# A change to a kernel

A Trainium2 kernel in raw Bass. Each change is traced through the code before it is run; then its result is given, and at the end why.

## The inputs

From the reference program:

~~~python
D_MODEL = 1024
BATCH = 1
SEQ = 256
DEPTH = 1
HEAD_DIM = 64
NSA_HEADS = 8
NSA_GROUPS = 2
NSA_REP = NSA_HEADS // NSA_GROUPS
CMP_BLOCK = 32
CMP_STRIDE = 16
CMP_HIDDEN = 256
SEL_BLOCK = 64
SEL_TOPK = 16
NSA_WINDOW = 512
NSA_QBLOCK = 128
SWA_HEADS = 8
SWA_KV_HEADS = 2
SWA_REP = SWA_HEADS // SWA_KV_HEADS
SWA_WINDOW = 128
SWA_QBLOCK = 128
D_FF = 4 * D_MODEL
NUM_BUCKETS = 32
MAX_DISTANCE = 1024
N_BIAS_HEADS = NSA_HEADS + SWA_HEADS
RMS_EPS = 1e-6
NSA_Q_DIM = NSA_HEADS * HEAD_DIM
NSA_KV_DIM = NSA_GROUPS * HEAD_DIM
SWA_Q_DIM = SWA_HEADS * HEAD_DIM
SWA_KV_DIM = SWA_KV_HEADS * HEAD_DIM
IN_SIZES = (NSA_Q_DIM,) + (NSA_KV_DIM,) * 6 + (3 * NSA_HEADS, SWA_Q_DIM, SWA_KV_DIM, SWA_KV_DIM, D_MODEL, D_MODEL)
IN_DIM = int(sum(IN_SIZES))
IN_OFFSETS = tuple(int(o) for o in np.cumsum(IN_SIZES)[:-1])
EPS = 1e-6
POOL_WINDOWS = (2, 4, 8, 16)
POOL_GROUPS = 4
POOL_WIDTH = D_MODEL // 2
POOL_GROUP_DIM = POOL_WIDTH // POOL_GROUPS
DN_HEADS = 8
CONV_WIDTH = 4
def setup_inputs(seed=0):
    out = dict(first_inputs(seed))
    for name, value in second_inputs(seed + 1).items():
        if name != "x":
            out[name + "_2"] = value
    return out
def setup_inputs(seed=0):
    import zlib
    import numpy as np
    out = dict(_drawn_inputs(seed))
    spreads = {}
    factors = {'attn_sinks': 6.288, 'dn_norm_w_2': 4.043, 'ffn_norm_w_2': 2.957}
    for name, (base, spread) in spreads.items():
        noise = np.random.default_rng([zlib.crc32(name.encode()), seed]).standard_normal(out[name].shape)
        drawn = base * np.exp(spread * noise) if base else spread * noise
        out[name] = jnp.asarray(drawn.astype(out[name].dtype))
    for name, factor in factors.items():
        out[name] = (out[name] * factor).astype(out[name].dtype)
    return out
~~~

## The kernel

This version passes the check below. Parts that the changes do not touch are left out, as marked.

~~~python
import concourse.bass as bass
from concourse import mybir
from contextlib import ExitStack
T = 256
D = 1024
UNITS = 457
class Sem:
    def __init__(self, handle):
        self.handle = handle
        self.value = 0
    def add(self, n):
        self.value += n
        return (self, self.value)
class Lane:
# ... lines 15 to 29 left out
    def do(self, fn, after=(), signal=True):
        self.wait(*after)
        if not signal:
# ... lines 33 to 55 left out
        return self.do(lambda e: e.reciprocal(out, in_), after)
    def memset(self, out, v, *after):
        return self.do(lambda e: e.memset(out, v), after)
    def reduce(self, out, in_, op, *after):
        return self.do(lambda e: e.tensor_reduce(out, in_, mybir.AxisListType.X, op), after)
class Act(Lane):
    def act(self, out, in_, func, *after, **kw):
        return self.do(lambda e: e.activation(out, in_, func, **kw), after)
class Pe(Lane):
    def mm(self, out, lhsT, rhs, start, stop, *after, signal=False):
        return self.do(lambda e: e.matmul(out, lhsT, rhs, start=start, stop=stop, skip_group_check=True),
                       after, signal)
    def tr(self, out, in_, ident, *after, signal=False):
        return self.do(lambda e: e.transpose(out, in_, ident), after, signal)
def program(nc, I, out, tap=None):
    F32 = mybir.dt.float32
    F32R = mybir.dt.float32r
    U32 = mybir.dt.uint32
    ALU = mybir.AluOpType
    AF = mybir.ActivationFunctionType
    RR, RW = 4, 3
    LS = RW - 1
    LD = LS + RR
    ctx = ExitStack()
    with ctx:
        sb = lambda name, shape, dt: ctx.enter_context(nc.sbuf_tensor(name, shape, dt))
        sem = lambda name: Sem(ctx.enter_context(nc.semaphore(name)))
        pe, act, dve, pool, sp = Pe(sem("pe")), Act(sem("act")), Vec(sem("dve")), Vec(sem("pool")), Lane(sem("sp"))
        if tap:
            _state["pool"], _state["lanes"] = pool, (pe, act, dve, pool, sp)
        big = sb("big", [128, 32768], F32)
        XH = sb("xh", [128, 8, T], F32R)
        XL = sb("xl", [128, 8, T], F32R)
        GH = sb("gh", [128, 8, T], F32R)
        GL = sb("gl", [128, 8, T], F32R)
        raw = sb("raw", [128, RR, 1024], F32)
        WH = sb("wh", [128, RW, 1024], F32R)
        WL = sb("wl", [128, RW, 1024], F32R)
        ident = sb("ident", [128, 128], F32)
        ones = sb("ones", [128, 128], F32)
        misc = sb("misc", [128, 1412], F32)
        ET = misc[:, 0:512].rearrange("p (n t) -> p n t", n=2)
        GATE = misc[:, 512:768]
        IOTA = misc[:, 768:896]
        RS2 = misc[:, 896:900]
        RS4 = misc[:, 900:902]
        VG = [misc[:, 900:1028], misc[:, 1028:1156], ones[:, :], ident[:, :]]
        TG = misc[:, 1156:1412]
        cols = sb("cols", [128, I["cols"].shape[1]], F32)
        banks = [ctx.enter_context(nc.psum_tensor(f"bank{i}", [128, 512], F32)) for i in range(8)]
        idle = [[] for _ in range(8)]
        class Arena:
            def __init__(self, at, end):
                self.at, self.end = at, end
            def take(self, n, m=None):
                a = big[:, self.at:self.at + n]
                self.at += n
                assert self.at <= self.end, (self.at, self.end)
                return a if m is None else a.rearrange("p (a b) -> p a b", b=m)
        def take_bank(i):
            free = idle[i]
            assert free is not None, f"bank {i} is in use"
            idle[i] = None
            return banks[i], free
        def quad(x):
            return x[:, :].rearrange("p (a b) -> p a b", b=128)
        def flat(x):
            return x.rearrange("p a b -> p (a b)")
        s_const = sem("const")
        s_ident = sem("ident")
        c_ready = sp.dma(cols[:, :], I["cols"], s_const)
        ones_ready = dve.memset(ones[:, :], 1.0)
        act.act(misc[:, 0:1], ones[:, 0:1], AF.Copy, ones_ready)
        COL = {}
        n = 0
        for name, w in (("mix_pre", 8), ("mix_post", 8), ("mlp_pre", 8), ("mlp_post", 8), ("mix2", 8), ("ffn", 8),
                        ("pool_scale", 4), ("conv", 96), ("dn", 1), ("eps", 1), ("mhalf", 1), ("bd", 8), ("atanh", 10)):
            COL[name] = cols[:, n:n + w]
            n += w
        EPS = COL["eps"]
        MHALF = COL["mhalf"]
        EPS_ = 1e-6
        BD = COL["bd"]
        def keep_warm(out, n):
            for _ in range(n):
                pe.mm(out, ones[:, :], ones[:, :], True, True, ones_ready)
        class Stream:
            def __init__(self):
                self.used = self.cut = self.got = 0
                self.ahead = LS
                self.share = 0
                self.early = [sem("early0"), sem("early1")]
                self.load_sem = [sem(f"load{i}") for i in range(RR)]
                self.load, self.hi, self.lo, self.done = {}, {}, {}, {}
            def fetch(self, upto):
                while self.got < min(upto, UNITS) and (self.got < RR or self.got - RR in self.lo):
                    v = self.got
                    self.load[v] = []
                    for w in self.cuts(v):
                        s = self.load_sem[v % RR] if w.stop == 1024 else self.early[v]
                        self.load[v].append(sp.dma(raw[:, v % RR, w], I["wst"][v][:, w], s, self.lo.get(v - RR)))
                    self.got += 1
            def split(self, upto):
                while self.cut < min(upto, UNITS) and (self.cut < RW or self.cut - RW in self.done):
                    v = self.cut
                    w_free = self.done.get(v - RW)
                    self.hi[v], self.lo[v] = [], []
                    for n, w in enumerate(self.cuts(v)):
                        x, h = raw[:, v % RR, w], WH[:, v % RW, w]
                        self.hi[v].append(act.act(h, x, AF.Copy, self.load[v][n], w_free))
                        own = w.stop - w.start - self.share
                        for lane, c in ((dve, slice(0, own)), (pool, slice(own, own + self.share))):
                            if c.start < c.stop:
                                self.lo[v].append(lane.tt(WL[:, v % RW, w][:, c], x[:, c], h[:, c].bitcast(F32),
                                                          ALU.subtract, self.load[v][n], self.hi[v][n], w_free))
                    self.cut += 1
            def cuts(self, v):
                return [slice(0, 512), slice(512, 1024)] if v < 2 else [slice(0, 1024)]
            def take(self):
                v = self.used
                self.used += 1
                self.fetch(v + LD + 1)
                self.split(v + self.ahead + 1)
                self.fetch(v + LD + 1)
                assert v < self.cut
                self.v = v
                return v, WH[:, v % RW, :], WL[:, v % RW, :], self.hi[v], self.lo[v]
        st = Stream()
        sides = []
        soon = []
        pending = []
        turns = [1]
        mains = [[0, 1, 2], 0]
        current = [None]
        place = [0]
        def tick():
            place[0] += 1
            for s in list(sides):
                if next(s, "end") == "end":
                    sides.remove(s)
        def later(n, fn):
            soon.append([n, fn])
        def flush():
            while pending:
                pending.pop(0)()
        def run_soon():
            for job in soon:
                job[0] -= 1
            while soon and soon[0][0] <= 0:
                soon.pop(0)[1]()
        def unit(parts, evac, hooks=None, at=0, hold=False):
            n = place[0] = 0
            if at == 0 and not hold:
                run_soon()
                flush()
            for _ in parts:
                n += 1
                if hooks and n in hooks:
                    hooks[n]()
                if n == at:
                    run_soon()
                    flush()
                if n <= turns[0]:
                    tick()
            for _ in range(n, turns[0]):
                tick()
            if not hold:
                flush()
            pending.append(evac)
# ... lines 225 to 242 left out
        def products(outs, free, x, ready, nk=8, k0=0, first=True, last=True, end=None):
            v, wh, wl, h_ok, l_ok = st.take()
            groups = len(outs)
            for g, o in enumerate(outs):
                for k in range(nk):
# ... lines 248 to 253 left out
                    t = pe.mm(o, b, xh, False, last and k == nk - 1, l_ok, signal=k == nk - 1 and g == groups - 1)
# ... lines 255 to 258 left out
        def two_products(oa, ob, free, x, ready, end):
            two = [(o, st.take()) for o in (oa, ob)]
            for k in range(8):
                xh, xl = x(k)
                c = slice(k * 128, k * 128 + 128)
                for o, (v, wh, wl, h_ok, l_ok) in two:
# ... lines 265 to 268 left out
                    t = pe.mm(o, wl[:, c], xh, False, k == 7, l_ok, signal=k == 7)
# ... lines 270 to 274 left out
        def tile(evac, x, ready, **kw):
            i = main_bank()
            b, free = take_bank(i)
            end = {}
            def ev():
                idle[i] = [evac(b[:, 0:T], end["t"])]
            unit(products([b[:, 0:T]], free, x, ready, end=end), ev, **kw)
        def scaled_by(stat, name):
            def spread():
                tok[name] = stat.into(RSB)
            return {"hooks": {1: stat.sums, 4: spread}, "at": 4}
        def tiles(evacs, x, ready, pair=True, stat=None, name=None):
            kw = scaled_by(stat, name) if stat else {}
            if pair:
                ia, ib = main_bank(), main_bank()
                (ba, fa), (bb, fb) = take_bank(ia), take_bank(ib)
                end = []
                def ev():
                    idle[ia] = [evacs[0](ba[:, 0:T], end[0])]
                    idle[ib] = [evacs[1](bb[:, 0:T], end[1])]
# ... lines 295 to 303 left out
        class Stat:
            def __init__(self, bank, n, *free, lane=None, ring=None, alone=1):
                self.alone, self.own = alone, []
                self.ring = ring or [SQ[:, i, :] for i in range(SQN)]
                self.bank, self.n, self.free, self.c = bank, n, list(free), 0
# ... lines 309 to 325 left out
            def sums(self, scale=None):
                b, free = take_bank(self.bank)
                for tile in range(2):
                    ts = slice(128 * tile, 128 * tile + 128)
                    o = b[:, tile:tile + 1]
                    pe.mm(o, ACC[:, ts], ones[:, 0:1], True, False, free, self.sum, ones_ready)
                    for n, (s, a) in enumerate(self.own):
                        t = pe.mm(o, s[:, ts], ones[:, 0:1], False, n == len(self.own) - 1, a,
                                  signal=n == len(self.own) - 1)
# ... lines 335 to 341 left out
            def spread(self):
                b = banks[self.bank]
                for tile in range(2):
                    t = pe.mm(b[:, T + 128 * tile:T + 128 * tile + 128],
                              RS2[:, 2 + tile:3 + tile].broadcast_to([128, 128]), ident[:, :], True, True, self.t,
                              tok["ident"], signal=True)
                return b[:, T:2 * T], t
            def into(self, dst, *after):
                rs, t = self.spread()
                a = act.act(dst, rs, AF.Copy, t, *after)
                idle[self.bank] = [a]
# ... lines 353 to 358 left out
        SQ = A.take(SQN * T, T)
        TMP = A.take(1024, T)
# ... lines 361 to 366 left out
        def scaled_side(gain, rs_name, name, free, last=None, pace=1):
# ... lines 368 to 372 left out
            for c in range(9):
# ... lines 374 to 381 left out
                for _ in range(pace):
# ... lines 383 to 428 left out
        S = [A.take(512, T) for i in range(NS_)]
# ... lines 430 to 442 left out
        stat = Stat(7, 8, ring=[SQ[:, i, :] for i in range(3)] + [TMP[:, i, :] for i in range(4)])
# ... lines 444 to 455 left out
        for c in range(8):
            stat.add(H[:, c, :], x_ok[c])
        def bias_side():
            VB = flat(QS)[0:16, 0:384]
            b, free = take_bank(6)
            t = pe.mm(b[0:16, 0:384], RELB, ONEH, True, True, free, bias_ok, signal=True)
            t = dve.tt(VB, b[0:16, 0:384], BMASK, ALU.add, t, bias_ok)
            idle[6] = [t]
# ... lines 464 to 497 left out
        def compress_side():
# ... lines 499 to 511 left out
            b, free = take_bank(7)
            for i, (w, x, which, ok) in enumerate(((W1K, CX, "w1k", "xkc"), (W1V, CV, "w1v", "xvc"))):
                for j in range(16):
                    while (which, j // 4) not in tok:
                        yield
                    t = pe.mm(b[0:30, T * i:T * i + T], x[:, j, :], w[:, j, :], j == 0, j == 15, free, tok[ok],
                              tok[which, j // 4], signal=j == 15)
# ... lines 519 to 525 left out
            for i in range(4):
                t = pe.tr(b[:, 32 * i:32 * i + 30], HTM[:, 128 * i:128 * i + 128], ident[0:30, 0:30], t, tok["ident"],
                          signal=i == 3)
# ... lines 529 to 531 left out
            for i in range(2):
                k = pe.mm(b[:, 128:158], W2K[:, i, :], HID[:, i, :], i == 0, i == 1, t, l1_ok, signal=True)
            for i in range(2):
                v = pe.mm(b[0:30, 160:224], HID[:, 2 + i, :], W2V[:, i, :], i == 0, i == 1, signal=True)
# ... lines 536 to 539 left out
            v = pe.mm(b[:, 256:320], SEL, VCS, True, True, v, signal=True)
# ... lines 541 to 544 left out
            idle[7] = [t, tok["kct"]]
        o_ok = [None, None]
        def compressed_side():
# ... lines 548 to 550 left out
            for tile in range(2):
# ... lines 552 to 554 left out
                for g in range(2):
                    bank, free = take_bank(6 + g)
                    r = slice(64 * g, 64 * g + 64)
                    sc = bank[:, 0:64].rearrange("p (a b) -> p a b", b=16)[:, :, 0:15]
                    for c in range(4):
                        t = pe.mm(sc[:, c, :], QN[r, c, ts], KCT[r, 15 * g:15 * g + 15], True, True, free,
                                  tok["kct"], tok[f"qn{c}"], signal=c == 3)
                    masked[g] = dve.tt(SC[:, tile, :, :].rearrange("p (c g) n -> p g c n", g=2)[:, g, :, 0:15], sc,
                                       m[:, :, 0:15].broadcast_to([128, 4, 15]), ALU.add, t)
                    idle[6 + g] = [masked[g]]
# ... lines 565 to 578 left out
            for tile in range(2):
                b, free = take_bank(6 + tile)
                t = pe.tr(b[:, 0:128], SC[:, tile, :, :].rearrange("p a b -> p (a b)"), ident[:, :], t1[tile],
                          pad_ok, tok["ident"], free, signal=True)
                done.append(act.act(PCT[tile], b[:, 0:128], AF.Copy, t, tok["w1"]))
            yield
            for tile in range(2):
                b = banks[6 + tile]
                t = pe.mm(b[:, :], PCT[tile], BDV.rearrange("p a b -> p (a b)"), True, True, done[tile], tok["bdv"],
                          signal=True)
                done[tile] = dve.tt(OA[:, tile, :, :], b[:, :].rearrange("p (a b) -> p a b", b=64),
                                    ST[:, tile, 3, :, None].broadcast_to([128, 8, 64]), ALU.mult, t, sc_ok[tile])
                idle[6 + tile] = [done[tile]]
# ... lines 592 to 601 left out
        def a_scores(s):
            tile, kind, c, g, heads, q, k, v, n, run = geometry(s)
            b, free = take_bank(3 + s % 2)
            r = slice(64 * g, 64 * g + 64)
            for i in range(2):
                cc = c // 2 * 2 + i
                t = pe.mm(b[:, T * i:T * i + n], q[r, cc, 128 * tile:128 * tile + 128], k[r, 0:n], True, True, free,
                          tok[("qn", "qn", "qs")[kind] + str(cc)], tok[("ks", "kw", "kk")[kind]], signal=i == 1)
            exps[s] = t
        def a_bias(s):
            tile, kind, c, g, heads, q, k, v, n, run = geometry(s)
            b = banks[3 + s % 2]
# ... lines 614 to 619 left out
            idle[3 + s % 2] = [t]
# ... lines 621 to 627 left out
        def a_transpose(s):
            tile, kind, c, g, heads, q, k, v, n, run = geometry(s)
            i = (5, 2)[s % 2]
            b, free = take_bank(i)
            for m in range(2 * (tile + 1)):
                t = pe.tr(b[:, 128 * m:128 * m + 128], S[s % NS_][:, m // (tile + 1), 128 * (m % (tile + 1)):
                                                                 128 * (m % (tile + 1)) + 128],
                          ident[:, :], free, exps[s], tok["ident"], signal=m == 2 * tile + 1)
            freed[s] = t
            pts[s] = t
        def a_evac(s):
            tile = steps[s][0]
            i = (5, 2)[s % 2]
            w = 256 * (tile + 1)
            t = act.act(PTS[s % NP_][:, 0:w], banks[i][:, 0:w], AF.Copy, pts[s], pv.get(s - NP_), tok["w1"])
            idle[i] = [t]
            pts[s] = t
        def a_values(s):
            tile, kind, c, g, heads, q, k, v, n, run = geometry(s)
            nb = tile + 1
            i = 6 + run % 2
            free = None
            if c == 0:
                _, free = take_bank(i)
            for m, h in enumerate(heads):
                for j in range(nb):
                    t = pe.mm(banks[i][:, 64 * h:64 * h + 64], PTS[s % NP_][:, (m * nb + j) * 128:(m * nb + j) * 128 + 128],
                              V[:, j, v:v + 64], j == 0, j == nb - 1, free, pts[s], tok["v"],
                              signal=m == 1 and j == nb - 1)
            pv[s] = t
        def a_finish(s):
            tile, kind, c, g, heads, q, k, v, n, run = geometry(s)
            if c < 3:
                return
            i = 6 + run % 2
            r = ST[:, tile, 4 + kind, :]
            if kind == 2:
                e = dve.tt(W8[:, tile, :], NM[:, run, :], NS, ALU.subtract, exps[s])
                e = act.act(W8[:, tile, :], W8[:, tile, :], AF.Exp, e)
                e = dve.tt(SUM[:, run, :], SUM[:, run, :], W8[:, tile, :], ALU.add, e)
                e = dve.recip(r, SUM[:, run, :], e)
            else:
                e = dve.recip(r, SUM[:, run, :], exps[s])
                e = dve.tt(r, r, GS[:, tile, 8 + 8 * kind:16 + 8 * kind], ALU.mult, e, tok["gs"])
            o = banks[i][:, :].rearrange("p (a b) -> p a b", b=64)
            sc = r[:, :, None].broadcast_to([128, 8, 64])
            if kind == 2:
                o_ok[1] = dve.tt(OB[:, tile, :, :], o, sc, ALU.mult, pv[s], e)
                idle[i] = [o_ok[1]]
            else:
                t = dve.tt(TMPO, o, sc, ALU.mult, pv[s], e, o_ok[0])
                idle[i] = [t]
                o_ok[0] = dve.tt(OA[:, tile, :, :], OA[:, tile, :, :], TMPO, ALU.add, t)
                if kind == 0:
                    return
            later(1, lambda: to_features((OA, OB)[kind // 2], 4 * (kind // 2), tile, o_ok[kind // 2], i))
        up_in = {}
        def to_features(src, chunk0, tile, ok, i):
            b, free = take_bank(i)
            for c in range(4):
                t = pe.tr(b[:, 128 * c:128 * c + 128], src[:, tile, 2 * c:2 * c + 2, :].rearrange("p a b -> p (a b)"),
                          ident[:, :], free, ok, signal=c == 3)
            ps = b[:, :].rearrange("p (a b) -> p a b", b=128)
            ts = slice(128 * tile, 128 * tile + 128)
            r = split_into(GH[:, chunk0:chunk0 + 4, ts], GL[:, chunk0:chunk0 + 4, ts], ps, t)
            idle[i] = list(r)
            for c in range(4):
                up_in.setdefault(chunk0 + c, []).extend(r)
        turn_list = []
        s = 0
        while s < len(steps):
            m = 2 if steps[s][0] == 0 else 1
            turn_list.append(list(range(s, s + m)))
            s += m
        stages = [[a_scores], [a_bias], [a_exp], [a_transpose], [a_evac], [a_values], [a_finish]]
        spread = ((4, 5), (2, 3), (1,), (6, 0))
        def attention_side():
            while "qn3" not in tok or "kw" not in tok or "bt" not in tok:
                yield
            n = len(turn_list)
            for turn in range(n + len(stages) - 1):
                while (turn >= 3 and "v" not in tok) or (turn >= 5 and "oc" not in tok) or (turn >= 12 and "qs3" not in tok):
                    yield
                for ks in spread:
                    for k in ks:
                        if 0 <= turn - k < n:
                            for s in turn_list[turn - k]:
                                stages[k][0](s)
                    yield
            tok["attn"] = True
        keep_warm(banks[7][:, 0:128], 8)
        turns[0] = 4
        sides.append(bias_side())
        tiles([ev_kc(KC2, "kc"), ev_kc(VC2, "vc"), ev_scale(KS, "ks", "rs1"), ev_scale(KW, "kw", "rs1")]
              + [ev_scale(QN[:, c, :], f"qn{c}", "rs1") for c in range(2)], xs, X, stat=stat, name="rs1")
        sides.append(compress_side())
        sides.append(compressed_side())
        for c in range(2, 4):
            tile(ev_scale(QN[:, c, :], f"qn{c}", "rs1"), xs, X)
        sides.append(attention_side())
        st.share = 448
        mains[:] = [[0, 1], 1]
        i0, i1 = 2, 0
        (b0, f0), (b1, f1) = take_bank(i0), take_bank(i1)
        half_rs = dve.ts(HRS, RS2[:, 2:4], 0.5, None, ALU.mult, None, stat.t)
        for u in range(4):
            def parts(u=u):
                v, wh, wl, h_ok, l_ok = st.take()
                for kk in range(2):
                    k = 2 * u + kk
                    w = slice(512 * kk, 512 * kk + 512)
                    for b, f, ts in ((b0, f0, slice(0, 128)), (b1, f1, slice(128, 256))):
                        pe.mm(b[:, :], XH[:, k, ts], wh[:, w], k == 0, False, f if u == 0 else None, h_ok, X[k])
                        pe.mm(b[:, :], XL[:, k, ts], wh[:, w], False, False)
                        t = pe.mm(b[:, :], XH[:, k, ts], wl[:, w], False, k == 7, l_ok, signal=kk == 1)
                        yield
                st.done[v] = tok["tm"] = t
            def ev(u=u):
                if u < 3:
                    return
                r = []
                for tile, (b, i) in enumerate(((b0, i0), (b1, i1))):
                    r += [act.act(V[:, tile, :], b[:, 0:384], AF.Copy, tok["tm"], stat.t, scale=RS2[:, 2 + tile:3 + tile]),
                          act.act(GT[:, tile, :], b[:, 384:408], AF.Tanh, tok["tm"], half_rs,
                                  scale=HRS[:, tile:tile + 1])]
                    idle[i] = r[-2:]
                tok["gs"] = dve.ts(GS, GT, 1.0, 0.5, ALU.add, ALU.mult, r)
                tok["v"] = r
            unit(parts(), ev)
        def ev_gate(dst, name):
            def f(ps, t):
                r = dve.tt(dst, ps, RSB, ALU.mult, t)
                def tanh():
                    tok[name] = act.act(dst, dst, AF.Tanh, r, scale=0.5)
                later(1, tanh)
                return r
            return f
        tile(ev_scale(KK, "kk", "rs1"), xs, X)
        for c in range(4):
            tile(ev_scale(QS[:, c, :], f"qs{c}", "rs1", "vb"), xs, X)
        for c in range(8):
            tile(ev_gate(SA[:, c, :], f"ga{c}"), xs, X)
        for c in range(8):
            tile(ev_gate(SB[:, c, :], f"gb{c}"), xs, X)
        flush()
        tok["x_read"] = st.done[st.v]
        settle()
        while soon:
            run_soon()
        if tap:
            tap("KCT", KCT, tok["kct"])
            tap("OA", OA, o_ok)
            tap("OB", OB, o_ok)
            tap("SA", SA, tok["ga7"])
        st.share = 0
        turns[0] = 1
        mains[:] = [[0, 1, 2], 0]
        Y = QN_QS
        YA, YB_ = flat(TMP[:, 0:2, :]), flat(TMP[:, 2:4, :])
        y_ok = {}
        hold = {}
        def up_pair(i):
            ends = [{}, {}]
            ids = [main_bank(), main_bank()]
            bs = [take_bank(j) for j in ids]
            for n, (gate, chunk0, name) in enumerate(((SA, 0, "ga"), (SB, 4, "gb"))):
                b, free = bs[n]
                def ev(n=n, gate=gate, name=name, b=b):
                    g = flat(gate[:, 2 * i:2 * i + 2, :])
                    a = dve.stt((YA, YB_)[n], g, 1.0, b[:, :], ALU.add, ALU.mult, ends[n]["t"],
                                [tok[name + str(c)] for c in (2 * i, 2 * i + 1)], hold.get("y"))
                    idle[ids[n]] = [a]
                    if n == 0:
                        hold["a"] = a
                        return
                    src = flat(SA[:, 2 * i:2 * i + 2, :])
                    s = dve.tt(src, YA, YB_, ALU.add, a, hold["a"])
                    hold["y"] = s
                    def parts_of_y():
                        h = act.act(flat(XH[:, 2 * i:2 * i + 2, :]), src, AF.Copy, s, tok["x_read"], scale=0.5)
                        l = dve.stt(flat(XL[:, 2 * i:2 * i + 2, :]), src, 0.5,
                                    flat(XH[:, 2 * i:2 * i + 2, :]).bitcast(F32), ALU.mult, ALU.subtract, h,
                                    tok["x_read"])
                        y_ok[2 * i] = y_ok[2 * i + 1] = [h, l]
                    later(1, parts_of_y)
                unit(products([b[:, 0:T], b[:, T:2 * T]], free, gs, up_in, nk=4, k0=chunk0, end=ends[n]), ev)
        for i in range(4):
            up_pair(i)
        g_free = st.done[st.v]
        flush()
        run_soon()
        if tap:
            tap("Y", XH[:, :, :].bitcast(F32), list(y_ok.values()))
        stat = Stat(7, 8)
        def ev_y(c):
            def f(ps, t):
                stat.add(ps, t)
                return act.act(Y[:, c, :], ps, AF.Copy, t)
            return f
        y_end = {}
        def turn(y, gain, gain_next, x_free, soon_=True, scale=None):
# ... lines 829 to 836 stand in the diff
                if c < 8:
                    m[c] = dve.stt(y[:, c, :], y[:, c, :], gain[:, c:c + 1], rs, ALU.mult, ALU.mult, t,
                                   y_end.get(c // 2))
                    a[c] = (pool if c else dve).tt(H[:, c, :], H[:, c, :], y[:, c, :], ALU.add, m[c])
                if c:
                    got[c - 1] = unscaled(c - 1, gain_next, a[c - 1], x_free)
            idle[old.bank] = [m[7]]
            def squares():
                for c in range(8):
                    stat.add(H[:, c, :], a[c])
                    yield
                tok["squares"] = True
            if soon_:
                list(squares())
            else:
                sides.append(squares())
            return got, list(a.values())
        tiles([ev_y(c) for c in range(8)], xs, y_ok)
        flush()
        X, h_ok = turn(Y, COL["mix_post"], COL["mlp_pre"], st.done[st.v], soon_=False)
        if tap:
            tap("H1", H, h_ok)
        A = Arena(BASE, 32768)
        QKV = A.take(24 * T, T)
        Q, K, VF = QKV[:, 0:8, :], QKV[:, 8:16, :], QKV[:, 16:24, :]
        SZ = A.take(2048, T)
        GA, GB = A.take(2048, T), A.take(2048, T)
        XA = A.take(1024, T)
        KB = A.take(2048, T)
        DC = A.take(2048, 128)
        LT = A.take(2048, 128)
        TT_AT = A.at
        TT = A.take(2048, 128)
        VB = A.take(2048, 128)
        KD = A.take(1024, 128)
        CT = [A.take(T) for _ in range(3)]
        SM = Arena(A.at, 32768)
        TRI, SUF, NEGM = SM.take(128), SM.take(128), SM.take(128)
        LM = SM.take(384, 128)
        BAW, BAWH, BAWL = SM.take(128), GH[:, 7, 0:128], GL[:, 7, 0:128]
        PW = SM.take(512, 128)
        ALOG, DTB = SM.take(8), SM.take(8)
        B2, G2, E2, U2, V2, NGC, EGC, ESF, RQ, RK, BRK, SS, BE = (SM.take(16, 8) for _ in range(13))
        W2 = SM.take(32, 16)
        INV = SM.take(68, 17)
        R16 = SM.take(64).rearrange("p (g k c) -> p g k c", g=4, k=2)
        T0 = flat(KB).rearrange("p (a b) -> p a b", b=128)
        VN = flat(VF).rearrange("p (a b) -> p a b", b=128)
        BAT = CT[2][0:16, :]
        s_l2 = sem("l2")
        for a, b in ((TRI, I["tri"]), (SUF, I["suf"]), (NEGM, I["negm"]), (LM, I["lmask"]), (BAW, I["baw"]),
                     (ALOG, I["alog"]), (DTB, I["dtb"]), (PW, I["poolw"]), (INV, I["inv"])):
            l2_ok = sp.dma(a, b, s_l2, hold["y"], [t for v in y_ok.values() for t in v])
        hid_ok, hid_free = {}, {}
        HT = [TMP[:, i, :] for i in range(3)]
        ht_free = [None] * 3
        def ev_hidden(n):
            def f(ps, t):
                ht = HT[n % 3]
                e = act.act(ht, ps, AF.Relu, t, ht_free[n % 3], hold.get("y"))
                r = dve.tt(ht, ht, ht, ALU.mult, e)
                later(1, lambda: rest(n, ht, r))
                return e
            return f
        def rest(n, ht, r):
            free = [hid_free.get(n - 8), g_free]
            a = act.act(GH[:, n % 8, :], ht, AF.Copy, r, *free)
            b = dve.tt(GL[:, n % 8, :], ht, GH[:, n % 8, :].bitcast(F32), ALU.subtract, a, *free)
            ht_free[n % 3] = b
            hid_ok[n % 8] = [a, b]
        f_end = [{} for _ in range(4)]
        f_stat = []
        def evac_f(i):
            b = banks[3 + i]
            s = [f_stat[0].add(b[:, T * c:T * c + T], f_end[i]["t"]) for c in range(2)]
            y_end[i] = dve.tt(Y[:, 2 * i:2 * i + 2, :], b[:, :].rearrange("p (a b) -> p a b", b=T),
                              RSA[:, None, :].broadcast_to([128, 2, T]), ALU.mult, s, tok["rs2"])
            idle[3 + i] = [y_end[i]]
        def mlp_out(q):
            for i in range(4):
                b, free = take_bank(3 + i) if q == 0 else (banks[3 + i], None)
# ... lines 918 to 929 left out
        def rs2_side():
            stat.sums()
            yield
            yield
            tok["rs2"] = dve.tt(RSA, RSB, RSB, ALU.mult, stat.into(RSB))
            r = dve.tt(RS4, RS2[:, 2:4], RS2[:, 2:4], ALU.mult, stat.t)
# ... lines 936 to 946 left out
        f_stat.append(Stat(7, 8, stat.used, ht_free, ring=[SQ[:, i, :] for i in range(3)] + [TMP[:, i, :] for i in range(4)],
                           alone=2))
        stat = f_stat[0]
# ... lines 950 to 957 left out
        def side_bank():
            n = 3 + side_at[0] % 4
            side_at[0] += 1
            b, free = take_bank(n)
            return n, b, free
        def quads(lhs, rhs, *after, tr=False):
            n, b, free = side_bank()
            for j in range(4):
                if tr:
                    t = pe.tr(quad(b)[:, j, :], lhs(j), ident[:, :], free, *after, signal=j == 3)
                else:
                    t = pe.mm(quad(b)[:, j, :], lhs(j), rhs(j), True, True, free, *after, signal=j == 3)
# ... lines 970 to 982 left out
        tile(ev_xa(3), xs, X, **scaled_by(stat, "rs3"))
        b7, f7 = take_bank(7)
        def beta_parts():
            for k in range(8):
# ... lines 987 to 989 left out
                tok["ba"] = pe.mm(b7[0:16, 0:T], BAWL[:, w], XH[:, k, :], False, k == 7, signal=k == 7)
# ... lines 991 to 994 left out
        def gates_side():
            t = dve.tt(BAT, b7[0:16, 0:T], RSB[0:16, :], ALU.mult, tok["ba"], tok["rs3"])
            for _ in range(3):
                yield
            for tile in range(2):
                t = pe.tr(b7[:, T + 16 * tile:T + 16 * tile + 16], BAT[:, 128 * tile:128 * tile + 128],
                          ident[0:16, 0:16], t, signal=True)
# ... lines 1002 to 1034 left out
            for _ in range(13):
                yield
            for tile in range(2):
                pe.mm(b7[:, 8 * tile:8 * tile + 8], TRI, G2[:, tile, :], True, True, g)
                d = pe.mm(b7[:, 16 + 8 * tile:24 + 8 * tile], SUF, G2[:, tile, :], True, True, signal=True)
# ... lines 1040 to 1047 left out
            idle[7] = [n, y]
            yield
            for i in range(6):
# ... lines 1051 to 1053 left out
                if 0 < i < 5:
                    n, b, t = tok[f"dm{i - 1}"]
                    t = dve.tt(DC[:, 4 * i - 4:4 * i, :], quad(b), NEGM[:, None, :].broadcast_to([128, 4, 128]), ALU.subtract, t)
                    idle[n] = [t]
# ... lines 1058 to 1097 left out
        def step(n, mm, evac, lag=1):
# ... lines 1099 to 1101 left out
            def second():
                k, b, t = got["x"]
                idle[k] = evac(b, t)
# ... lines 1105 to 1108 left out
        def four_sums(n):
            k, b, free = side_bank()
            for h in range(4):
                for tile in range(2):
                    t = pe.mm(b[:, 4 * tile + h:4 * tile + h + 1], SQ4[:, h, half(tile)], ones[:, 0:1], True, True,
                              free, tok[f"s{(8, 0)[n // 2] + 4 * (n % 2) + h}"], signal=tile == 1)
# ... lines 1115 to 1381 left out
        def pool_side():
            for g in range(4):
# ... lines 1384 to 1398 left out
                for _ in range(8):
                    yield
                i, b, free = side_bank()
                t = pe.mm(b[:, 0:T], PW[:, g, :], x, True, True, free, t, l2_ok, signal=True)
# ... lines 1403 to 1406 left out
                idle[i] = [l]
# ... lines 1408 to 1441 left out
        for i in range(4):
            bi = main_bank()
            b, free = take_bank(bi)
            end = {}
            def ev(i=i, b=b, bi=bi, end=end):
                g = flat(GA[:, 2 * i:2 * i + 2, :])
                a = dve.stt(g, g, 1.0, b[:, :], ALU.add, ALU.mult, end["t"], [tok[f"ga{c}"] for c in range(8)])
                idle[bi] = [a]
# ... lines 1450 to 1483 left out
        stat = Stat(7, 8, og_read, lane=dve)
# ... lines 1485 to 1490 left out
        def mixed_chunk(c):
            X[c] = unscaled(c, COL["ffn"], h_ok[c], og_read)
            stat.add(H[:, c, :], h_ok[c])
# ... lines 1494 to 1504 left out
        XT = [A.take(128) for _ in range(4)]
        CA = [[A.take(256) for _ in range(2)] for _ in range(2)]
# ... lines 1507 to 1520 left out
        def residual_side():
            for tile in range(2):
                for half_ in range(2):
                    b, free = accs[2 * tile + half_]
                    for c in range(4):
                        t = pe.mm(b[:, 128 * c:128 * c + 128], H[:, 4 * half_ + c, 128 * tile:128 * tile + 128],
                                  ident[:, :], c == 0, False, free, list(h_ok.values()), signal=c == 3)
# ... lines 1528 to 1531 left out
        def pair_bank():
            i = pairs[pair_at[0] % len(pairs)]
            pair_at[0] += 1
            b, free = take_bank(i)
            return i, b, free
        def scores(h):
            i, b, free = pair_bank()
            for tile in range(2):
                for k in range(2):
                    t = pe.mm(b[:, 256 * tile + 128 * k:256 * tile + 128 * k + 128],
                              QP[:, 2 * h + k, 128 * tile:128 * tile + 128], KEYS[:, 2 * h + k, :], True, True,
                              free, tok[f"q{2 * h}"], tok[f"q{2 * h + 1}"], l3_ok, signal=tile == 1 and k == 1)
            tok["qp_read"] = t
            def out():
                a = act.act(flat(SC[:, 4 * h:4 * h + 4, :]), b[:, :], AF.Copy, t, mixed)
                idle[i] = [a]
# ... lines 1548 to 1588 left out
        def topk_side():
# ... lines 1590 to 1605 left out
            for _ in range(4):
                yield
            g = act.act(TS, TS, AF.Exp, g)
            for _ in range(8):
# ... lines 1610 to 1614 left out
            for _ in range(4):
                yield
            i, b, free = pair_bank()
            for tile in range(2):
                for n, src in enumerate((FP, FJ)):
                    t = pe.tr(b[:, 256 * n + 128 * tile:256 * n + 128 * tile + 128],
                              src[:, tile, :, :].rearrange("p h k -> p (h k)"), ident[:, :], free,
                              picked, signal=n == 1 and tile == 1)
            for _ in range(3):
                yield
            a = act.act(ET, b[:, :].rearrange("p (n t) -> p n t", n=2), AF.Copy, t)
            idle[i] = [a]
            i, b, free = pair_bank()
            for tile in range(2):
                t = pe.tr(b[:, 128 * tile:128 * tile + 128], TS[:, tile, :, :].rearrange("p h k -> p (h k)"),
                          ident[:, :], free, g, signal=tile == 1)
            for _ in range(3):
                yield
            g = act.act(GATE, b[:, 0:256], AF.Copy, t)
            idle[i] = [g]
# ... lines 1635 to 1638 left out
            for _ in range(8):
# ... lines 1640 to 1653 left out
        tiles([ev_query(u) for u in range(4)], xs, X, stat=stat, name="rs4")
        tile(ev_query(4), xs, X)
        accs += [take_bank(3 + i) for i in range(4)]
# ... lines 1657 to 1672 left out
        def build_side():
# ... lines 1674 to 1686 left out
            def multiply(g):
                i, b, free = pair_bank()
                for j in range(4):
                    vg_free[j] = pe.mm(b[:, 128 * j:128 * j + 128], onehot[g % 4][:, j, 0, :].bitcast(F32), VG[j],
                                       True, True, free, flats[g, j], signal=True)
# ... lines 1692 to 1703 left out
            def fill(g):
                i, b, t, g4, a, n = table[g]
                t0 = 4 * g
                idle[i] = [a]
                assert n == progress[0]
                if n < 128:
                    last["act"] = act.act(ACTS[:, n:128, t0:t0 + 4], g4[:, n:128, :], AF.Copy, t, a, tok["chosen"])
                    idle[i] = [last["act"]]
# ... lines 1712 to 1774 left out
        for n in range(125):
            def up_parts(n=n):
                v, wh, wl, h_ok_, l_ok = st.take()
                s = (n + 4) % 8
                for tile in range(2):
                    a = XH[:, s, 128 * tile:128 * tile + 128]
                    b = XL[:, s, 128 * tile:128 * tile + 128]
                    for half_ in range(2):
                        o, _ = accs[2 * tile + half_]
# ... lines 1784 to 1786 left out
                    for half_ in range(2):
                        o, _ = accs[2 * tile + half_]
                        w = slice(512 * half_, 512 * half_ + 512)
                        t = pe.mm(o[:, :], b, wh[:, w], False, False, signal=half_ == 1)
# ... lines 1791 to 1796 left out
        for tile, half_, n in [(0, 0, 125), (0, 1, 125), (0, 0, 126), (0, 1, 126), (0, 0, 127), (0, 1, 127)] + [
                (1, half_, n) for half_ in range(2) for n in range(125, 128)]:
            v, wh, wl, h_ok_, l_ok = three[n]
            o, _ = accs[2 * tile + half_]
# ... lines 1801 to 1806 left out
            out_ok[tile, half_] = pe.mm(o[:, :], b, wh[:, w], False, n == 127, signal=n == 127)
        for tile in range(2):
            fs = FS[:, 4 * tile:4 * tile + 4]
            (o0, _), (o1, _) = accs[2 * tile:2 * tile + 2]
# ... lines 1811 to 1822 left out
        with nc.Block() as block:
            @block.sync
            def _(e):
                sp.emit(e)
            @block.gpsimd
            def _(e):
                pool.emit(e)
            @block.tensor
            def _(e):
                pe.emit(e)
            @block.scalar
            def _(e):
                act.emit(e)
            @block.vector
            def _(e):
# ... lines 1838 to 1949 left out
~~~

## The check

Each version is built for the chip and then run in the instruction-level simulator with its race detector on. The run must end, and the outputs must be finite and agree with the reference within bounds. A version can fail by a data race, a semaphore race, a deadlock, NaN or inf, wrong values, a read of memory that it has not written, or a refusal by the build. The simulator fills memory that was never written with NaN and refuses most reads of bytes that still belong to an earlier tile.

## Change 1, to the kernel above

~~~diff
--- before.py
+++ after.py
@@ -829,8 +829,10 @@
             nonlocal stat
             st.ahead = LS
             stat.sums(scale)
+            keep_warm(banks[stat.bank][:, T:T + 128], 0)
             st.split(st.used + RW)
             rs, t = stat.spread()
+            keep_warm(banks[stat.bank][:, 128:256], 10)
             old, stat = stat, Stat(6, 8, stat.used, lane=dve)
             m, a, got = {}, {}, {}
             for c in range(9):
~~~

### Trace

1. Hunk, inside `turn`. Line one adds `keep_warm(banks[stat.bank][:, T:T + 128], 0)` between `stat.sums(scale)` and `st.split(...)`. Line two adds `keep_warm(banks[stat.bank][:, 128:256], 10)` right after `rs, t = stat.spread()` and before `stat` is rebound. It touches one PSUM bank, the old Stat's, columns 128 to 255. It adds no semaphore.

2. What does the first added line emit? `for _ in range(n)` with n = 0 runs no trip. The slice 256:384 is formed but no instruction is queued. This line has no effect on the machine.

3. What does the second line emit? Ten trips of `pe.mm(out, ones[:, :], ones[:, :], True, True, ones_ready)`. Both operands are the [128,128] fp32 `ones` tile in SBUF, and the output is [128,128] fp32, 512 bytes per partition inside one 2 KiB bank. These are legal for TensorE. `signal` defaults to False, so no semaphore value moves and later counts on `pe` are unchanged. Trips 1, 5 and 10 are the same instruction.

4. Is `ones` still ones at the first use? For `X, h_ok = turn(Y, COL["mix_post"], COL["mlp_pre"], ...)`, the statistic's matmuls also use `ones[:, 0:1]`. `VG` names `ones[:, :]` as a later buffer, for the build stage, which follows. Even other finite contents would reach only columns that nobody reads, so values are not at risk here.

5. Which bank is it? Before the first call, `stat = Stat(7, 8)`, so `stat.bank` is 7. The rebinding to `Stat(6, 8, ...)` comes after the added line, so the target is bank 7 on this call.

6. Do the ten writes damage data in bank 7? `sums` writes columns 0 and 1. `spread` writes `b[:, T + 128 * tile:...]`, which is 256:384 and 384:512, and returns `b[:, T:2 * T]`. Columns 128:255 are disjoint from all of these. Each write has start True; the Trainium skill's page on PSUM says this clears written-bits over the bank, not data. Both spread matmuls are complete groups with start and stop True, so no open sum is lost. The bytes hold.

7. Do the ten writes meet another engine in bank 7? The next use of `rs` is `m[c] = dve.stt(y[:, c, :], y[:, c, :], gain[:, c:c + 1], rs, ALU.mult, ALU.mult, t, ...)`. Here `rs` is columns 256:511 of bank 7, all 128 partitions, read by VectorE. Its waits are `t` and `y_end.get(c // 2)`. `t` is the token of the second spread matmul, with `signal=True`; it was taken before the ten matmuls and does not cover them.

8. Could another wait hold VectorE until the warm-up ends? On the first call `y_end` is `{}`, so `get` gives None. `y[:, c, :]` in Y was written by earlier ScalarE copies. The warm-up has no signal, so no token names its end. Conversely, the ten matmuls wait only on `ones_ready`, long met, so PE issues them straight behind the spread. Once `t` fires, VectorE may begin `m[0]` at the moment warm-up trip 1 writes bank 7. Queue order on PE says nothing to VectorE.

9. Do different columns excuse it? The Trainium skill's PSUM page states that a TensorE write and a VectorE read in one bank and quadrant at once collide, even on disjoint columns, and that colliding reads return wrong data. Both accesses cover partitions 0 to 127, so all four quadrants meet. With eight reads `m[0]` to `m[7]` and ten matmuls starting at the same event, overlap is expected.

10. Remaining places. `idle[old.bank] = [m[7]]` hands bank 7 on after the last VectorE read; later PE writers follow the warm-up in PE order. The hidden lines of `spread`'s predecessor do not matter, since `self.t` gates the spread itself. No new wait exists, so no cycle forms, and no unwritten bytes are read.

11. Weighing: the zero-count line is inert, and values, counts and shapes hold. The unordered TensorE write against the VectorE read of bank 7 is met on the first `turn`. The forecast is a PSUM bank conflict reported as a data race; the remaining doubt is whether the detector works by bank or by bytes.

Verdict before the run: it fails with a data race (chance of passing: 27 in 100).

### Result

The version failed with a data race.

~~~text
PsumBankConflict: PSUM bank conflict (core 0): DVE READ(bank7) and the earlier PE WRITE(bank7) both use PSUM bank 7, partitions 0-31, and nothing orders them: the earlier instruction is PE instruction #1428 and engine DVE is only synchronized with PE instructions through #1418.
Prior Instruction I-3914 :  PE Matmult out=[dt.float32@bank7_set+128:[[512, 128], [1, 128]]] in=[dt.float32@ones_set:[[128, 128], [1, 128]], dt.float32@ones_set:[[128, 128], [1, 128]]] start_tensor_calc=True stop_tensor_calc=True tile_size=(128, 128) tile_position=(0, 0) 
Current Instruction I-18053 : DVE TensorScalarPtr wait:S[pe]>=154 out=[dt.float32@big_set+4864:[[32768, 128], [1, 256]]] in=[dt.float32@big_set+4864:[[32768, 128], [1, 256]], dt.float32@cols_set+8:[[169, 128], [1, 1]], dt.float32@bank7_set+256:[[512, 128], [1, 256]]] op0=AluOpType.mult reverse0=False op1=AluOpType.mult reverse1=False apply_transpose=False is_tensor_scalar_addr=False is_scalar_tensor_tensor=True is_tensor_tensor_scan=False negate_second_output=False  update:S[dve]++1
~~~

## Trying a fix

Steps 7 to 9 found it: PE #1428 is a warm-up matmul on bank 7 columns 128:256; the DVE read at column 256 waits for `S[pe]>=154`, which reaches only #1418, the second spread matmul. The tenth warm-up matmul must signal and replace `t`.

~~~diff
--- before.py
+++ after.py
@@ -833,5 +833,6 @@
             st.split(st.used + RW)
             rs, t = stat.spread()
-            keep_warm(banks[stat.bank][:, 128:256], 10)
+            keep_warm(banks[stat.bank][:, 128:256], 9)
+            t = pe.mm(banks[stat.bank][:, 128:256], ones[:, :], ones[:, :], True, True, ones_ready, signal=True)
             old, stat = stat, Stat(6, 8, stat.used, lane=dve)
             m, a, got = {}, {}, {}
~~~

Ten matmuls remain, in the same place. The last one signals, and since matmuls complete in order its token covers the spread and all ten, so every `m[c]` reads bank 7 afterwards. Columns 256:511 keep their data. The extra count on `pe` enters later tokens through `Sem.add`. The signalled matmul waits only on the early `ones_ready`, so no cycle forms. Left-out lines after the later `turn` call are the remaining doubt. Chance of passing: 93 in 100.

The patched version passed the check.

The run confirms that the signalled tenth matmul satisfies the check; the patched version was not run on a chip. The patch cures the fault by making `m[0]` to `m[7]` wait for all ten matmuls, and it gives up their overlap with the warm-up. The cause's "must signal and replace `t`" is too strong: the ten matmuls could also stand before `stat.spread()`, the first of them waiting for `stat.t`.

## Why change 1 failed

The deciding rule is in the Trainium skill's page on PSUM: two engines in one bank and quadrant at once collide, disjoint columns included. The message applies the same rule by bank and partitions. Before the change, the second spread matmul was the last PE write in the bank ahead of the reads, so waiting for its token was enough.

On a chip the failing lines leave the same overlap open; by the skill page it raises `PSUM_COLLISION` and colliding reads mostly return wrong data (not run).

The trace in hindsight. The forecast was right. Steps 7 to 9 decided it, and they hold. The message's gap, 1428 − 1418 = 10, matches step 3's ten unsignalled trips.

Step 11 left one doubt open, "whether the detector works by bank or by bytes". The skill page cited in step 9 gives bank and quadrant as the chip's rule; the message settles the doubt for the detector, naming bank 7, partitions 0-31, with PE at column 128 and DVE at 256. The patched version keeps the columns disjoint in the same bank and passes once the reads wait for the tenth matmul.

To carry over. When matmuls are added to a PSUM bank after the token that a reader in that bank waits on, and they share a quadrant with its read, check that a wait orders the two: the reader waits for a signal covering the added writes, or the added writes wait for the reader; disjoint columns do not separate two engines in one bank and quadrant.
